# A change to a kernel

A Trainium2 kernel in Tile. Each change is traced through the code before it is run; then its result is given, and at the end why.

## The inputs

From the reference program:

~~~python
D_MODEL = 2048
BATCH = 1
SEQ = 1024
DEPTH = 1
CTX_LEN = 256
GRID_W = 64
N_DIR = 2
D_MIX = D_MODEL
SSD_WIDTH = D_MIX // 2
GDN_WIDTH = D_MIX - SSD_WIDTH
SSD_HEAD_DIM = 64
SSD_HEADS = SSD_WIDTH // SSD_HEAD_DIM
SSD_GROUPS = 2
SSD_HEADS_PER_GROUP = SSD_HEADS // SSD_GROUPS
SSD_STATE = 128
SSD_CONV_DIM = SSD_WIDTH + 2 * SSD_GROUPS * SSD_STATE
GDN_HEAD_DIM = 128
GDN_HEADS = GDN_WIDTH // GDN_HEAD_DIM
GDN_CONV_DIM = 3 * GDN_WIDTH
CONV_K = 5
CHUNK = 128
EPS = 1e-6
OFF_XBC = D_MIX
OFF_DT = OFF_XBC + SSD_CONV_DIM
OFF_QKV = OFF_DT + N_DIR * SSD_HEADS
OFF_BETA = OFF_QKV + GDN_CONV_DIM
OFF_ALPHA = OFF_BETA + N_DIR * GDN_HEADS
IN_DIM = OFF_ALPHA + N_DIR * GDN_HEADS
kernel_name = 'hybrid_ssd_gdn_prefix_dit'
_drawn_inputs = setup_inputs
def setup_inputs(seed: int = 0) -> dict:
    key = jax.random.key(seed)
    ks = jax.random.split(key, 20)
    f32 = jnp.float32
    def nrm(k, shape, s):
        return jax.random.normal(k, shape, f32) * s
    return {
        'x': nrm(ks[0], (BATCH, SEQ, D_MODEL), 1.0),
        'c': nrm(ks[1], (BATCH, D_MODEL), 1.0),
        'ctx': nrm(ks[2], (BATCH, CTX_LEN, D_MODEL), 1.0),
        'c_ctx': nrm(ks[3], (D_MODEL,), 1.0),
        'w_ada': nrm(ks[4], (DEPTH, D_MODEL, 3 * D_MODEL), 0.5 * D_MODEL ** -0.5),
        'b_ada': nrm(ks[5], (DEPTH, 3 * D_MODEL), 0.01),
        'pre_norm_w': 1.0 + nrm(ks[6], (DEPTH, D_MODEL), 0.05),
        'post_norm_w': 1.0 + nrm(ks[7], (DEPTH, D_MODEL), 0.05),
        'w_in': nrm(ks[8], (DEPTH, D_MODEL, IN_DIM), D_MODEL ** -0.5),
        'conv_ssd_w': nrm(ks[9], (DEPTH, CONV_K, SSD_CONV_DIM), CONV_K ** -0.5),
        'conv_ssd_b': nrm(ks[10], (DEPTH, SSD_CONV_DIM), 0.02),
        'conv_gdn_w': nrm(ks[11], (DEPTH, CONV_K, GDN_CONV_DIM), CONV_K ** -0.5),
        'ssd_a_log': jnp.log(jax.random.uniform(ks[12], (DEPTH, N_DIR, SSD_HEADS), f32, 1.0, 16.0)),
        'ssd_dt_bias': _dt_bias_init(ks[13], (DEPTH, N_DIR, SSD_HEADS)),
        'ssd_d': 1.0 + nrm(ks[14], (DEPTH, SSD_HEADS), 0.1),
        'ssd_norm_w': 1.0 + nrm(ks[15], (DEPTH, SSD_WIDTH), 0.05),
        'gdn_a_log': jnp.log(jax.random.uniform(ks[16], (DEPTH, N_DIR, GDN_HEADS), f32, 1.0, 16.0)),
        'gdn_dt_bias': _dt_bias_init(ks[17], (DEPTH, N_DIR, GDN_HEADS)),
        'gdn_norm_w': 1.0 + nrm(ks[18], (DEPTH, GDN_HEAD_DIM), 0.05),
        'w_out': nrm(ks[19], (DEPTH, D_MIX, D_MODEL), D_MIX ** -0.5),
    }
def setup_inputs(seed=0):
    import zlib
    import numpy as np
    out = dict(_drawn_inputs(seed))
    spreads = {}
    factors = {'ctx': 5.364,
     'c_ctx': 7.95,
     'b_ada': 4.902,
     'post_norm_w': 3.73,
     'conv_ssd_b': 7.994,
     'ssd_d': 4.766,
     'ssd_norm_w': 4.248,
     'gdn_norm_w': 7.333}
    for name, (base, spread) in spreads.items():
        noise = np.random.default_rng([zlib.crc32(name.encode()), seed]).standard_normal(out[name].shape)
        drawn = base * np.exp(spread * noise) if base else spread * noise
        out[name] = jnp.asarray(drawn.astype(out[name].dtype))
    for name, factor in factors.items():
        out[name] = (out[name] * factor).astype(out[name].dtype)
    return out
~~~

## The kernel

This version passes the check below. Parts that the changes do not touch are left out, as marked.

~~~python
from contextlib import ExitStack
import concourse.bass as bass
import concourse.tile as tile
from concourse import mybir
from concourse._compat import with_exitstack
F32 = mybir.dt.float32
F32R = mybir.dt.float32r
F16 = mybir.dt.float16
I32 = mybir.dt.int32
AF = mybir.ActivationFunctionType
ALU = mybir.AluOpType
P = 128
DM = 2048
KB = DM // P
KH = KB // 2
NL = 1024
NC = 256
T = NL + NC
NCH = T // P
NLC = NL // P
# ... lines 21 to 26 stand in the diff
EXP_BITS = 0x7F800000
OFF_XBC = 2048
OFF_DT = 3584
OFF_QKV = 3616
OFF_BETA = 6688
class Layer:
    def __init__(self, ctx, tc, a, out):
        self.ctx, self.tc, self.nc, self.a, self.out = ctx, tc, tc.nc, a, out
        self.pool = lambda name, bufs=1, **kw: ctx.enter_context(tc.tile_pool(name=name, bufs=bufs, **kw))
        self.const = self.pool("const")
        self.phase_pool = None
        self.psum = self.pool("psum", bufs=1, space=bass.MemoryType.PSUM)
        self.dram = self.pool("dram", space=bass.MemoryType.DRAM)
        self.ncopy = 0
    def phase(self, **tags):
        if self.phase_pool is not None:
            self.phase_pool.close()
        self.phase_pool = ExitStack()
        self.phase_tags = tags
        self.psm = self.phase_pool.enter_context(self.tc.tile_pool(name="psm", bufs=1, space=bass.MemoryType.PSUM,
                                                                   reuse_waits="tile"))
    def ps(self, tag="m"):
        return self.psm.tile([P, 512], F32, tag=tag, name="ps_" + tag, bufs=self.phase_tags[tag])
    def psd(self):
        return self.psum.tile([P, 512], F32, tag="d", name="ps_d", bufs=2)
    def pss(self):
        return self.psum.tile([P, 512], F32, tag="s", name="ps_s", bufs=1)
    def c(self, shape, name):
        return self.const.tile(shape, F32, tag=name, name=name)
    def m(self, shape, name):
        return self.mix.tile(shape, F32, tag=name, name=name)
    def transpose(self, out, in_):
        n = in_.shape[0]
        self.nc.tensor.transpose(out=out, in_=in_, identity=self.ident[:n, :n])
# ... lines 61 to 65 left out
        self.mneg = self.m([P, 2, P], "mneg")
# ... lines 67 to 78 left out
        self.ysq = self.c([P, 9], "ysq")
# ... lines 80 to 98 left out
    def inverse_of(self, pool, a, b):
        t = pool.tile([P, 1], F32, tag="inv", name="inv", bufs=6)
# ... lines 101 to 103 left out
    def params(self):
        nc, a = self.nc, self.a
        ld = self.ctx_start.enter_context(self.tc.tile_pool(name="ld", bufs=1, side="right"))
        r1 = ld.tile([112, P], F32, tag="r1", name="r1")
        r2 = ld.tile([81, P], F32, tag="r2", name="r2")
        r3 = ld.tile([120, P], F32, tag="r3", name="r3")
        rd = ld.tile([8, 2], F32, tag="rd", name="rd")
        rd2 = ld.tile([8, 2, 64], F32, tag="rd2", name="rd2")
# ... lines 112 to 119 left out
        q(out=r2[72:80], in_=a["ssd_norm_w"].rearrange("o (k p) -> (o k) p", p=P))
        q(out=r2[80:81], in_=a["gdn_norm_w"])
        q(out=r3, in_=a["conv_gdn_w"].rearrange("o t (k p) -> (o t k) p", p=P))
        q(out=rd, in_=a["ssd_d"].rearrange("o (b h) -> (o b) h", h=2))
        tn = ld.tile([32, P], F32, tag="tn", name="tn")
        nc.scalar.activation(out=tn, in_=r1[0:32], func=AF.Tanh, scale=0.5)
        nc.vector.scalar_tensor_tensor(out=tn, in0=tn, scalar=1.0, in1=r1[0:32], op0=ALU.add, op1=ALU.mult)
        nc.vector.tensor_scalar(out=r1[0:32], in0=tn, scalar1=0.5, scalar2=None, op0=ALU.mult)
        nc.vector.tensor_copy(out=rd2, in_=rd.unsqueeze(2).to_broadcast([8, 2, 64]))
        pt = self.ps()
        self.transpose(pt[:, 0:112], r1)
# ... lines 131 to 140 stand in the diff
        nc.gpsimd.memset(self.cw.bitcast(F32), 0.0)
        nc.vector.tensor_copy(out=self.cw[:, :, 0:4], in_=c4.bitcast(F32))
# ... lines 143 to 151 stand in the diff
        nc.vector.tensor_scalar(out=self.cw_ssd, in0=cols[:, 112:172], scalar1=0.5, scalar2=None, op0=ALU.mult)
        nc.vector.tensor_scalar(out=self.cb_ssd, in0=cols[:, 172:184], scalar1=0.5, scalar2=None, op0=ALU.mult)
        nc.vector.tensor_scalar(out=self.cw_gdn, in0=cols[:, 193:313], scalar1=0.5, scalar2=None, op0=ALU.mult)
    def ada_pool(self, st):
        return st.enter_context(self.tc.tile_pool(name="ada", bufs=2, side="right", reuse_waits="tile"))
    def start(self):
        nc, a = self.nc, self.a
        self.params()
        xs = ExitStack()
        ld = self.ada_pool(xs)
        xp = xs.enter_context(self.tc.tile_pool(name="xp", bufs=2, side="right"))
        U = self.U = self.utp.tile([P, KB, T], F32, tag="u", name="u")
        U16 = U.bitcast(F16)
        self.u16 = [[U16[:, k, i * T:(i + 1) * T] for k in range(KB)] for i in range(2)]
        self.x_tiles(xp)
        self.sh = self.st.tile([P, KB, 2], F32, tag="sh", name="sh", bufs=1)
        self.sc = self.st.tile([P, KB, 2], F32, tag="sc", name="sc", bufs=1)
# ... lines 169 to 171 left out
        for j2 in range(KB // 2):
            self.ada_block(ld, j2)
            for j in (2 * j2, 2 * j2 + 1):
                for m in zb:
                    for h in range(2):
                        nc.tensor.matmul(out=pz[m, h], lhsT=wt[m][j // KH][:, j % KH], rhs=U[:, j, h * 512:h * 512 + 512],
                                         start=(j == 0), stop=(j == KB - 1))
# ... lines 179 to 183 left out
    def u_split(self, ld):
        nc = self.nc
        ssq = ld.tile([P, 2], F32, tag="ssq", name="ssq", bufs=1)
        jk = ld.tile([P, KB * 2], F32, tag="jk", name="jk")
        for i, (src, f) in enumerate(((self.sc, (2.0 * DM) ** 0.5), (self.sh, 2.0 ** 0.5))):
            nc.scalar.activation(out=jk, in_=src.rearrange("p k s -> p (k s)"), func=AF.Square, scale=f * 1.01,
                                 accum_out=ssq[:, i:i + 1])
# ... lines 191 to 197 left out
    def x_tiles(self, ld):
        nc, a = self.nc, self.a
        for t in range(NCH):
# ... lines 201 to 203 left out
            ss = ld.tile([P, 4], F32, tag="ss", name="ss")
            r = ld.tile([P, 1], F32, tag="rx", name="rx")
            for g in range(4):
                jk = ld.tile([P, 512], F32, tag="jx", name="jx", bufs=1)
# ... lines 208 to 212 left out
            for g in range(4):
                pt = self.ps()
# ... lines 215 to 236 left out
    def gate_rows(self):
        st = ExitStack()
        ld = self.ada_pool(st)
# ... lines 240 to 248 left out
    def ada_block(self, ld, j2):
        nc = self.nc
        pt = self.pss()
        for i in range(2):
# ... lines 253 to 256 left out
            for q in range(2):
                self.transpose(pt[:, (2 * q + i) * 4:(2 * q + i) * 4 + 4], row[:, q * P:(q + 1) * P])
        pc = ld.tile([P, 4, 4], F32, tag="pc", name="pc")
        nc.vector.tensor_copy(out=pc.rearrange("p a b -> p (a b)"), in_=pt[:, 0:16])
        for q in range(2):
            j = 2 * j2 + q
            sh, sc = self.sh[:, j], self.sc[:, j]
            nc.vector.scalar_tensor_tensor(out=sh, in0=pc[:, 2 * q, 0:2], scalar=self.b_ada[:, j:j + 1],
                                           in1=pc[:, 2 * q, 2:4], op0=ALU.add, op1=ALU.add)
            nc.vector.scalar_tensor_tensor(out=sc, in0=pc[:, 2 * q + 1, 0:2], scalar=self.b_ada[:, KB + j:KB + j + 1],
                                           in1=pc[:, 2 * q + 1, 2:4], op0=ALU.add, op1=ALU.add)
            nc.vector.tensor_scalar(out=sc, in0=sc, scalar1=1.0, scalar2=self.pre_w[:, j:j + 1],
                                    op0=ALU.add, op1=ALU.mult)
            for s, lo, n in ((0, 0, NL), (1, NL, NC)):
                u = self.U[:, j, lo:lo + n]
                nc.vector.tensor_scalar(out=u, in0=u, scalar1=sc[:, s:s + 1], scalar2=sh[:, s:s + 1],
                                        op0=ALU.mult, op1=ALU.add)
    def w_raw(self, col, n=P, spare=False):
        out = []
        for h in range(2):
            if spare:
                w = self.w16_tile().bitcast(F32).rearrange("p a k n -> p (a k n)").rearrange("p (k n) -> p k n", n=P)
            else:
                w = self.w_tile()
            w = w[:, :, 0:n]
            self.w_load(w, h, col, 0, n)
            out.append(w)
        return out
    def w_load(self, w, h, col, o, n):
        src = self.a["w_in"][0, h * KH * P:(h + 1) * KH * P, col:col + n]
        self.nc.sync.dma_start(out=w[:, :, o:o + n], in_=src.rearrange("(k p) n -> p k n", p=P))
# ... lines 288 to 294 stand in the diff
        ssq = self.wp.tile([P, 2], F32, tag="wsq", name="wsq", bufs=4)
        for h in range(2):
            nc.scalar.activation(out=w16[h][:, 0], in_=w[h], func=AF.Square, accum_out=ssq[:, h:h + 1])
        t = self.scale_of(self.wp, ssq, 2)
        for h in range(2):
            nc.scalar.activation(out=w16[h][:, 0], in_=w[h], func=AF.Copy, scale=t)
            nc.vector.scalar_tensor_tensor(out=w16[h][:, 1], in0=w[h], scalar=t, in1=w16[h][:, 0],
                                           op0=ALU.mult, op1=ALU.subtract)
        return w16, self.inverse_of(self.wp, t, self.us)
    def w_pair(self, col):
        if self.ahead is None:
            self.ahead = (col, self.split(self.w_raw(col)))
        assert self.ahead[0] == col
        w = self.ahead[1]
        self.ahead = None
        i = self.plan.index(col)
        if i + 1 < len(self.plan):
            n = self.plan[i + 1]
            self.ahead = (n, self.split(self.w_raw(n)))
        return w
    def products(self, ps, w16, k, lo, n):
        for i, (a, b) in enumerate(((0, 0), (0, 1), (1, 0))):
            self.nc.tensor.matmul(out=ps, lhsT=w16[k // KH][:, a, k % KH], rhs=self.u16[b][k][:, lo:lo + n],
                                  start=(k == 0 and i == 0), stop=(k == KB - 1 and i == 2))
    def group(self, w16, lo, n):
        ps = self.psd()[:, 0:n]
        for k in range(KB):
            self.products(ps, w16, k, lo, n)
        return ps
    def z_evac(self, m, h, ps, inv):
        nc = self.nc
        t = self.tmp.tile([P, 512], F32, tag="t", name="t")
        f = 0.5
        if inv is not None:
            f = self.wp.tile([P, 1], F32, tag="hinv", name="hinv", bufs=4)
            nc.vector.tensor_scalar(out=f, in0=inv, scalar1=0.5, scalar2=None, op0=ALU.mult)
        nc.scalar.activation(out=t, in_=ps, func=AF.Tanh, scale=f)
        nc.vector.scalar_tensor_tensor(out=t, in0=t, scalar=1.0, in1=ps, op0=ALU.add, op1=ALU.mult)
        nc.scalar.activation(out=t, in_=t, func=AF.Copy, scale=f)
        nc.sync.dma_start(out=self.zd[m][:, h * 512:h * 512 + 512], in_=t)
    def z_blocks(self, ms):
        wt = {m: self.split(self.w_raw(m * P)) for m in ms}
        pz = {(m, h): self.psd() if i == 0 else self.ps() for i, m in enumerate(ms) for h in range(2)}
        for k in range(KB):
# ... lines 339 to 341 left out
        for m in ms:
            for h in range(2):
                self.z_evac(m, h, pz[m, h], wt[m][1])
    def z_block(self, m):
        w, inv = self.w_pair(m * P)
        for h in range(2):
            self.z_evac(m, h, self.group(w, h * 512, 512), inv)
    def conv_block(self, col, taps, bias, ctx_too, pool=None):
        nc = self.nc
        w, inv = self.w_pair(col)
# ... lines 352 to 358 stand in the diff
            if bias is None:
                nc.scalar.activation(out=o, in_=ps, func=AF.Copy, scale=taps[2])
            else:
                nc.scalar.activation(out=o, in_=ps, func=AF.Identity, scale=taps[2], bias=bias)
            o3 = o.rearrange("p (r c) -> p r c", c=rl)
            p3 = ps.rearrange("p (r c) -> p r c", c=rl)
            for tap in (0, 1, 3, 4):
                s = tap - 2
                lo_o, hi_o = max(0, -s), rl - max(0, s)
                nc.vector.scalar_tensor_tensor(out=o3[:, :, lo_o:hi_o], in0=p3[:, :, lo_o + s:hi_o + s],
                                               scalar=taps[tap], in1=o3[:, :, lo_o:hi_o],
                                               op0=ALU.mult, op1=ALU.add)
            t = self.tmp.tile([P, 512], F32, tag="t", name="t")
            nc.scalar.activation(out=t[:, 0:n], in_=o, func=AF.Tanh)
            nc.vector.scalar_tensor_tensor(out=o, in0=t[:, 0:n], scalar=1.0, in1=o, op0=ALU.add, op1=ALU.mult)
        return d
    def ssd_block(self, b, ctx_too=True, pool=None):
        taps = self.cw_ssd[:, b::12]
        return self.conv_block(OFF_XBC + b * P, taps, self.cb_ssd[:, b:b + 1], ctx_too, pool)
    def gdn_block(self, b, ctx_too=True):
        taps = self.cw_gdn[:, b::24]
        return self.conv_block(OFF_QKV + b * P, taps, None, ctx_too)
    def gates(self):
        nc, a = self.nc, self.a
        st = ExitStack()
        ld = st.enter_context(self.tc.tile_pool(name="gt", bufs=1, side="right", reuse_waits="tile"))
        t_ = lambda shape, name: ld.tile(shape, F32, tag=name, name=name)
# ... lines 386 to 389 left out
        w16, inv = self.split(w, 64)
# ... lines 391 to 397 left out
        for g, n in ((0, 8), (8, 2)):
            pt = self.ps()
# ... lines 400 to 408 left out
        be = t_([P, NCH, 16], "be")
# ... lines 410 to 412 left out
        N = NCH * 48
# ... lines 414 to 430 left out
        nc.vector.scalar_tensor_tensor(out=x, in0=x, scalar=0.0, in1=p, op0=ALU.max, op1=ALU.add)
        la = t_([P, NCH, 48], "la")
        nc.vector.tensor_tensor(out=la, in0=x, in1=neg.unsqueeze(1).to_broadcast([P, NCH, 48]), op=ALU.mult)
        self.gr = self.dram.tile([48, T], F32, tag="gr", name="gr")
        for d in range(2):
            rows = t_([48, T], f"rows{d}")
            for g, n in ((0, 4), (4, 4), (8, 2)):
                pt = self.ps()
                for i in range(n):
                    nc.tensor.matmul(out=pt[0:48, i * P:(i + 1) * P], lhsT=la[:, g + i], rhs=self.mask[:, d],
                                     start=True, stop=True)
                nc.scalar.copy(out=rows[:, g * P:(g + n) * P], in_=pt[0:48, 0:n * P])
            for lo in (16 * d, 32 + 8 * d):
                n = 16 if lo < 32 else 8
                nc.sync.dma_start(out=self.gr[lo:lo + n], in_=rows[lo:lo + n])
        pf, pb, pt = self.ps(), self.ps(), self.ps()
        for c in range(NCH):
            o = slice(c * 48, (c + 1) * 48)
            nc.tensor.matmul(out=pf[:, o], lhsT=self.mask[:, 0], rhs=la[:, c], start=True, stop=True)
            nc.tensor.matmul(out=pb[:, o], lhsT=self.mask[:, 1], rhs=la[:, c], start=True, stop=True)
            nc.tensor.matmul(out=pt[:, o], lhsT=self.ones, rhs=la[:, c], start=True, stop=True)
        G = self.G = self.m([P, 48, NCH], "G")
        for d, src in ((0, pf), (1, pb)):
            for lo, n in ((16 * d, 16), (32 + 8 * d, 8)):
                nc.vector.tensor_copy(out=G[:, lo:lo + n, :],
                                      in_=src[:, 0:480].rearrange("p (c j) -> p j c", j=48)[:, lo:lo + n, :])
        tot = pt[:, 0:480].rearrange("p (c j) -> p j c", j=48)
        self.eG = self.m([P, 48, NCH], "eG")
        wE = t_([P, 48, NCH], "wEt")
        self.wE = self.m([P, 16, NCH], "wE")
# ... lines 461 to 467 stand in the diff
        nc.vector.tensor_copy(out=self.wE, in_=wE[:, 32:48])
# ... lines 469 to 483 stand in the diff
            nc.scalar.activation(out=sq[:, 0:n * P], in_=src[:, g * P:(g + n) * P], func=AF.Square)
            for c in range(n):
                nc.tensor.matmul(out=pn[:, o + g + c:o + g + c + 1], lhsT=sq[:, c * P:(c + 1) * P],
                                 rhs=self.ones[:, 0:1], start=True, stop=True)
        nc.vector.tensor_scalar(out=nrm[:, 0:18], in0=pn[:, 0:18], scalar1=EPS, scalar2=None, op0=ALU.add)
        self.pow_(inv[:, 0:18], nrm[:, 0:18], self.mhalf)
        kn = t_([P, NCH], "kn")
        self.pow_(kn, nrm[:, 0:NCH], self.phalf)
# ... lines 492 to 535 stand in the diff
        Q = 2 * NCH
        ft = t_([P, NCH, 32], "ft")
        d1 = self.dram.tile([Q, 4, 32, 32], F32, tag="d1", name="d1", bufs=2)
        d2 = self.dram.tile([Q, 4, 32, 32], F32, tag="d2", name="d2", bufs=2)
        for b in range(4):
            s = slice(32 * b, 32 * b + 32)
# ... lines 542 to 557 stand in the diff
        nc.sync.dma_start(out=xc, in_=d2.rearrange("q b j i -> (b j) q i"))
        xt = t_([P, Q, 32], "xt")
        nc.vector.transpose(out=xt, in_=xc)
        f, g = slice(0, NCH), slice(NCH, Q)
        et = t_([P, NCH, 64], "et")
        for b in range(4):
            s = slice(32 * b, 32 * b + 32)
# ... lines 565 to 576 stand in the diff
        D = (xt[:, f], xc[:, g])
        DT = (xc[:, f], xt[:, g])
        for c in range(NCH):
            for d, r, s in pairs:
# ... lines 581 to 586 stand in the diff
            for d, r, s in (pairs[0], pairs[3]):
                nc.tensor.matmul(out=v3(p3)[B(s), c], lhsT=D[d][B(s), c], rhs=vt[B(s), c], start=True, stop=True)
        for d, r, s in pairs:
            nc.vector.tensor_copy(out=A[B(r), d, :, B(s)], in_=v3(pm)[B(r)])
        for d, r, s in (pairs[0], pairs[3]):
            o = 0 if d == 0 else 32
            nc.vector.tensor_copy(out=et[B(s), :, o:o + 32], in_=v3(p3)[B(s)])
        H = lambda b: slice(64 * b, 64 * b + 64)
        vt2 = t_([P, NCH, 64], "xc")
        for g0 in range(0, NCH, 5):
            pv = self.ps()
            p4 = pv[:, 0:320].rearrange("p (c i) -> p c i", i=64)
            for i in range(5):
                c = g0 + i
                for d, r, s in ((0, 0, 1), (1, 1, 0)):
                    nc.tensor.matmul(out=p4[H(s), i], lhsT=A[H(r), d, c, H(s)], rhs=et[H(r), c], start=True, stop=True)
            nc.scalar.copy(out=vt2[:, g0:g0 + 5], in_=p4)
            pm = self.ps()
            p5 = pm[:, 0:320].rearrange("p (c i) -> p c i", i=64)
            for i in range(5):
                c = g0 + i
                for d, r, s in ((0, 0, 1), (1, 1, 0)):
                    nc.tensor.matmul(out=p5[H(r), i], lhsT=vt2[H(s), c], rhs=A[H(s), d, c, H(s)], start=True, stop=True)
            for d, r, s in ((0, 0, 1), (1, 1, 0)):
                nc.vector.tensor_copy(out=A[H(r), d, g0:g0 + 5, H(s)], in_=p5[H(r)])
# ... lines 612 to 638 stand in the diff
                                                           in1=o[:, c], op0=ALU.mult, op1=ALU.add)
                        else:
                            nc.scalar.activation(out=o[:, c], in_=ps[:, P:2 * P], func=AF.Copy,
# ... lines 642 to 673 stand in the diff
        nc.vector.tensor_tensor(out=ss, in0=ss, in1=s2, op=ALU.mult)
        nc.vector.tensor_scalar(out=ss, in0=ss, scalar1=1.0 / (P * P), scalar2=EPS, op0=ALU.mult, op1=ALU.add)
# ... lines 676 to 694 stand in the diff
        R, PD = 4, 64
        hs = [slice(d * 16 + Q * R, d * 16 + Q * R + R) for d in range(2)]
        bc = lambda ap, n: ap.unsqueeze(2).to_broadcast([P, R, n])
        btok = t_([P, NCH, P], "btok")
        for g, n in ((0, 4), (4, 4), (8, 2)):
            pt = self.ps("y")
            for i in range(n):
                self.transpose(pt[:, i * P:(i + 1) * P], BT[:, (g + i) * P:(g + i + 1) * P])
            nc.scalar.copy(out=btok[:, g:g + n].rearrange("p c k -> p (c k)"), in_=pt[:, 0:n * P])
        h4 = lambda ap: ap.rearrange("p (r q) -> p r q", q=PD)
        yb = t_([P, NLC, R * PD], "yb")
        def xtok(c):
            px = self.ps("x")
            for b in range(2):
                self.transpose(px[:, b * P:(b + 1) * P], xT[b][:, c * P:(c + 1) * P])
            return h4(px[:, 0:2 * P])
        def state(d, c, px, H, first, ps):
            xd = t_([P, R, PD], f"xd{d}", bufs=2)
            nc.vector.tensor_tensor(out=xd, in0=px, in1=bc(self.dtw[:, hs[d], c], PD), op=ALU.mult)
# ... lines 714 to 719 left out
            else:
                nc.vector.tensor_tensor(out=Hn, in0=H, in1=bc(self.cd[:, hs[d], c], PD), op=ALU.mult)
                nc.vector.tensor_tensor(out=Hn, in0=h4(pst), in1=Hn, op=ALU.add)
            return Hn
        def off(d, c, H, po):
# ... lines 725 to 727 left out
        H = None
        for i, c in enumerate([9, 8, 7, 6, 5, 4, 3, 2, 1, 0]):
            ps = self.ps("z")
            if c < NLC:
                po = off(1, c, H, ps)
                nc.vector.tensor_tensor(out=h4(yb[:, c]), in0=h4(po), in1=bc(self.eG[:, hs[1], c], PD), op=ALU.mult)
            if i < NCH - 1:
                H = state(1, c, xtok(c), H, i == 0, ps)
        H = None
        for i, c in enumerate([8, 9, 0, 1, 2, 3, 4, 5, 6, 7]):
            px = xtok(c)
            ps = self.ps("z")
            if c < NLC:
# ... lines 741 to 763 left out
                po = off(0, c, H, ps)
# ... lines 765 to 768 left out
            if i < NCH - 1:
                H = state(0, c, px, H, i == 0, ps)
            if c < NLC:
                pt = self.ps("x")
# ... lines 773 to 779 left out
    def ssd_norm(self, g, hf, xT):
        nc, sp = self.nc, self.sp
        t_ = lambda shape, name, **kw: sp.tile(shape, F32, tag=name, name=name, **kw)
# ... lines 783 to 808 left out
        pb = self.ps("y")
# ... lines 810 to 842 left out
    def wo_prep(self, g):
# ... lines 844 to 847 left out
        for i, q in enumerate(qs):
# ... lines 849 to 855 left out
            jk = self.tmp.tile([P, 512], F32, tag="t", name="jkw").bitcast(F16)
            nc.scalar.activation(out=jk.rearrange("p (k n) -> p k n", n=WO), in_=raw[q], func=AF.Square,
                                 accum_out=ssq[:, i:i + 1])
# ... lines 859 to 871 left out
    def finish(self, first):
# ... lines 873 to 875 left out
        t_ = lambda shape, name, **kw: fp.tile(shape, F32, tag=name, name=name, **kw)
        ss = t_([P, NLC, 8], "sso")
        raw = [t_([P, DM], f"raw{t}") for t in range(NLC)]
        gp = t_([P, DM], "gp")
# ... lines 880 to 885 left out
        w16, inv, banks = first
        for g in range(NWO):
            if g + 1 < NWO:
                ahead = self.wo_prep(g + 1)
            for t in range(NLC):
# ... lines 891 to 896 left out
                jk = t_([P, WO], "jko", bufs=2)
                nc.scalar.activation(out=jk, in_=o, func=AF.Square, accum_out=ss[:, t, g:g + 1])
                if g == NWO - 1:
                    r = t_([P, 1], "ro", bufs=2)
                    nc.vector.tensor_reduce(out=r, in_=ss[:, t], axis=mybir.AxisListType.X, op=ALU.add)
                    nc.vector.tensor_scalar(out=r, in0=r, scalar1=1.0 / DM, scalar2=EPS, op0=ALU.mult, op1=ALU.add)
                    self.pow_(r, r, self.mhalf)
                    for s in (slice(0, NL), slice(NL, DM)):
                        x = t_([P, NL], "xo", bufs=2)
                        nc.sync.dma_start(out=x, in_=a["x"][0, t * P:(t + 1) * P, s])
                        o = raw[t][:, s]
                        nc.vector.scalar_tensor_tensor(out=o, in0=o, scalar=r, in1=gp[:, s], op0=ALU.mult, op1=ALU.mult)
                        nc.vector.tensor_tensor(out=x, in0=o, in1=x, op=ALU.add)
                        nc.sync.dma_start(out=self.out[0, t * P:(t + 1) * P, s], in_=x)
            if g + 1 < NWO:
                w16, inv = ahead
        st.close()
    def y_scale(self):
# ... lines 915 to 917 left out
        nc.scalar.activation(out=jk8, in_=self.ssd_nw, func=AF.Square, scale=(512.0 ** 0.5) * 1.01, accum_out=sq[:, 0:1])
        nc.vector.tensor_reduce(out=sq[:, 1:2], in_=self.ysq[:, 0:8], axis=mybir.AxisListType.X, op=ALU.add)
        self.ys = self.c([P, 1], "ys")
        self.nc.vector.tensor_copy(out=self.ys, in_=self.scale_of(self.wp, sq, 2))
    def build(self):
        tc = self.tc
        self.zd = [self.dram.tile([P, NL], F32, tag=f"zd{m}", name=f"zd{m}") for m in range(16)]
        self.yd = [self.dram.tile([P, NL], F32, tag=f"yd{m}", name=f"yd{m}") for m in range(16)]
        self.y2 = [self.dram.tile([P, 2, NL], F16, tag=f"y2{m}", name=f"y2{m}") for m in range(4)]
        self.yr = [self.dram.tile([P, NL], F32, tag=f"yr{m}", name=f"yr{m}") for m in range(8)]
        main = ExitStack()
        pool = lambda name, bufs: main.enter_context(tc.tile_pool(name=name, bufs=bufs))
        self.utp = self.pool("ut", 1)
# ... lines 931 to 942 stand in the diff
        off = dict(z=0, s=OFF_XBC, g=OFF_QKV)
        self.plan = [off[k] + m * P for k, m in steps if k in off]
        self.ahead = None
        self.ctx_start = ExitStack()
        self.st = self.ctx_start.enter_context(tc.tile_pool(name="st", bufs=2, side="right"))
        self.phase(m=5)
        self.constants()
        self.start()
# ... lines 951 to 970 stand in the diff
                    gp.close()
                    self.phase(x=2, y=2, z=1)
                    self.sp = sp.enter_context(tc.tile_pool(name="sp", bufs=1, side="right", reuse_waits="tile"))
            elif k == "Q":
                self.ssd_quarter(m, [blocks["s", 2 * m + b] for b in range(2)], blocks["s", 8 + m // 2], blocks["s", 10 + m // 2])
            elif k == "N":
                self.y_scale()
                for hf in range(2):
                    self.ssd_norm(0, hf, None)
            elif k == "Z":
                self.z_blocks([7])
            elif k == "F":
                self.y_load()
                w16, inv = self.wo_prep(0)
                for hf in range(2):
                    self.ssd_norm(1, hf, [blocks["s", 4 + b] for b in range(4)])
                banks = {}
                self.phase(m=5)
# ... lines 989 to 991 left out
        sp.close()
        main.close()
        self.finish((w16, inv, banks))
# ... lines 995 to 998 left out
_INS = ['x', 'c', 'ctx', 'c_ctx', 'w_ada', 'b_ada', 'pre_norm_w', 'post_norm_w', 'w_in', 'conv_ssd_w', 'conv_ssd_b',
        'conv_gdn_w', 'ssd_a_log', 'ssd_dt_bias', 'ssd_d', 'ssd_norm_w', 'gdn_a_log', 'gdn_dt_bias', 'gdn_norm_w',
# ... lines 1001 to 1017 left out
~~~

## The check

Each version is built for the chip and then run in the instruction-level simulator with its race detector on. The run must end, and the outputs must be finite and agree with the reference within bounds. A version can fail by a data race, a semaphore race, a deadlock, NaN or inf, wrong values, a read of memory that it has not written, or a refusal by the build. The simulator fills memory that was never written with NaN and refuses most reads of bytes that still belong to an earlier tile. Tile gives a tile its slot at its first write; tiles of one tag take their slots in the order in which the code first writes them, while other ready work may be reordered; a deadlock over slots is found when the kernel is built.

## Change 1, to the kernel above

~~~diff
--- before.py
+++ after.py
@@ -21,6 +21,8 @@
 ROW = 64
 EPS = 1e-6
 NWO = 8
+WB = 6
+CB = 5
 WO = DM // NWO
 NEG = -1.0e30
 TOP = 2.0 ** 14
@@ -131,10 +133,10 @@
         self.transpose(pt[:, 112:193], r2)
         self.transpose(pt[:, 193:313], r3)
         self.transpose(pt[:, 313:321], rd2.rearrange("p a b -> p (a b)"))
-        cols = self.c([P, 321], "cols")
+        cols = ld.tile([P, 321], F32, tag="cols", name="cols")
         nc.vector.tensor_copy(out=cols, in_=pt[:, 0:321])
         cc = cols[:, 0:32].rearrange("p (j k) -> p k j", j=2)
-        self.c4 = c4 = self.const.tile([P, KB, 4], F32R, tag="c4", name="c4")
+        self.c4 = c4 = ld.tile([P, KB, 4], F32R, tag="c4", name="c4")
         nc.vector.tensor_copy(out=c4[:, :, 0:2], in_=cc)
         nc.vector.tensor_tensor(out=c4[:, :, 2:4], in0=cc, in1=c4[:, :, 0:2].bitcast(F32), op=ALU.subtract)
         self.cw = ld.tile([P, KB, P], F32R, tag="cw", name="cw")
@@ -143,9 +145,12 @@
         self.b_ada = cols[:, 32:80]
         self.pre_w = cols[:, 80:96]
         self.post_w = cols[:, 96:112]
-        self.ssd_nw = cols[:, 184:192]
-        self.gdn_nw = cols[:, 192:193]
-        self.ssd_d = cols[:, 313:321]
+        kept = self.c([P, 17], "kept")
+        nc.vector.tensor_copy(out=kept[:, 0:9], in_=cols[:, 184:193])
+        nc.vector.tensor_copy(out=kept[:, 9:17], in_=cols[:, 313:321])
+        self.ssd_nw = kept[:, 0:8]
+        self.gdn_nw = kept[:, 8:9]
+        self.ssd_d = kept[:, 9:17]
         self.cw_ssd = self.c([P, 60], "cw_ssd")
         self.cb_ssd = self.c([P, 12], "cb_ssd")
         self.cw_gdn = self.c([P, 120], "cw_gdn")
@@ -288,7 +293,7 @@
     def w16_tile(self):
         return self.w_tile().rearrange("p k n -> p (k n)").bitcast(F16).rearrange("p (i k n) -> p i k n", i=2, n=P)
     def w_tile(self):
-        return self.wp.tile([P, KH, P], F32, tag="w", name="w", bufs=7)
+        return self.wp.tile([P, KH, P], F32, tag="w", name="w", bufs=WB)
     def split(self, w, n=P):
         nc = self.nc
         w16 = [self.w16_tile()[:, :, :, 0:n] for _ in range(2)]
@@ -352,7 +357,7 @@
         tp = self.wp.tile([P, 5], F32, tag="taps", name="taps", bufs=4)
         nc.vector.tensor_scalar(out=tp, in0=taps, scalar1=inv, scalar2=None, op0=ALU.mult)
         taps = [tp[:, t:t + 1] for t in range(5)]
-        d = (pool or self.cv).tile([P, T], F32, tag="cv", name="cv", bufs=6)
+        d = (pool or self.cv).tile([P, T], F32, tag="cv", name="cv", bufs=CB)
         for lo, n, rl in ((0, 512, ROW), (512, 512, ROW)) + (((NL, NC, NC),) if ctx_too else ()):
             ps = self.group(w, lo, n)
             o = d[:, lo:lo + n]
@@ -461,7 +466,6 @@
         self.cd = self.m([P, 48, NCH], "cd")
         self.dt = self.m([P, 32, NCH], "dt")
         self.dtw = self.m([P, 32, NCH], "dtw")
-        self.neG = self.m([P, 16, NCH], "neG")
         nc.scalar.activation(out=self.eG, in_=G, func=AF.Exp)
         nc.vector.tensor_tensor(out=wE, in0=tot, in1=G, op=ALU.subtract)
         nc.scalar.activation(out=wE, in_=wE, func=AF.Exp)
@@ -469,15 +473,13 @@
         nc.scalar.activation(out=self.cd, in_=tot, func=AF.Exp)
         nc.vector.tensor_copy(out=self.dt, in_=x[:, :, 0:32].rearrange("p c j -> p j c"))
         nc.vector.tensor_tensor(out=self.dtw, in0=self.dt, in1=wE[:, 0:32], op=ALU.mult)
-        nc.vector.tensor_scalar(out=self.neG, in0=self.eG[:, 32:48], scalar1=-1.0, scalar2=None, op0=ALU.mult)
         st.close()
-    def gdn_prep(self, h, qT, kT, vT):
+    def gdn_post(self, h, qT, kT, vT):
         nc, sp = self.nc, self.gp
         t_ = lambda shape, name, **kw: sp.tile(shape, F32, tag=name, name=name, **kw)
-        ktok = t_([P, NCH, P], "ktok")
         vr = vT.rearrange("p (c k) -> p c k", k=P)
         nrm = t_([P, 20], "nrm")
-        inv = t_([P, 20], "inv")
+        inv = t_([P, 20], "inv", bufs=3)
         pn = self.ps()
         for src, o, g, n in ((kT, 0, 0, 4), (kT, 0, 4, 4), (kT, 0, 8, 2), (qT, NCH, 0, 4), (qT, NCH, 4, 4)):
             sq = self.tmp.tile([P, 512], F32, tag="t", name="sq")
@@ -492,44 +494,53 @@
         ik2 = t_([P, NCH], "ik2")
         nc.vector.tensor_tensor(out=ik2, in0=inv[:, 0:NCH], in1=inv[:, 0:NCH], op=ALU.mult)
         pb = t_([P, 2, NCH], "pb")
-        pw = t_([P, 2, NCH], "pw")
+        pw = t_([P, 2, NCH], "pw", bufs=3)
+        nb = t_([P, 2, NCH], "nb", bufs=3)
         for d in range(2):
             nc.vector.tensor_tensor(out=pb[:, d], in0=self.beta[:, d * 8 + h], in1=ik2, op=ALU.mult)
-            nc.vector.tensor_tensor(out=pw[:, d], in0=pb[:, d], in1=self.wE[:, d * 8 + h], op=ALU.mult)
-        nb = t_([P, 2, NCH], "nb")
         nc.vector.tensor_scalar(out=nb, in0=pb, scalar1=-1.0, scalar2=None, op0=ALU.mult)
+        for d in range(2):
+            nc.vector.tensor_tensor(out=pw[:, d], in0=nb[:, d], in1=self.wE[:, d * 8 + h], op=ALU.mult)
+        vq = self.dram.tile([P, NCH, 2, P], F32, tag="vq", name="vq", bufs=3)
+        for g, n in ((0, 4), (4, 4), (8, 2)):
+            pt = self.ps()
+            for i in range(n):
+                self.transpose(pt[:, i * P:(i + 1) * P], vT[:, (g + i) * P:(g + i + 1) * P])
+            nc.vector.tensor_tensor(out=vr[:, g:g + n], in0=pt[:, 0:n * P].rearrange("p (c k) -> p c k", k=P),
+                                    in1=kn[:, g:g + n].unsqueeze(2).to_broadcast([P, n, P]), op=ALU.mult)
+        nc.sync.dma_start(out=vq[:, :, 0], in_=vr)
+        nc.sync.dma_start(out=vq[:, 0:NLC, 1], in_=qT[:, 0:NL].rearrange("p (c k) -> p c k", k=P))
+        return dict(kT=kT, vq=vq, inv=inv, pw=pw, nb=nb)
+    def decay(self, e, d, h, c):
+        nc = self.nc
+        nc.vector.scalar_tensor_tensor(out=e, in0=e, scalar=self.G[:, 32 + d * 8 + h, c:c + 1],
+                                       in1=self.mneg[:, d], op0=ALU.subtract, op1=ALU.min)
+    def gdn_prep(self, h, D):
+        nc, sp = self.nc, self.gp
+        t_ = lambda shape, name, **kw: sp.tile(shape, F32, tag=name, name=name, **kw)
+        kT = D["kT"]
+        D["ktok"] = ktok = t_([P, NCH, P], "ktok", bufs=2)
         for g, n in ((0, 4), (4, 4), (8, 2)):
             pt = self.ps()
             for i in range(n):
                 self.transpose(pt[:, i * P:(i + 1) * P], kT[:, (g + i) * P:(g + i + 1) * P])
             nc.scalar.copy(out=ktok[:, g:g + n].rearrange("p c k -> p (c k)"), in_=pt[:, 0:n * P])
-            pt = self.ps()
-            for i in range(n):
-                self.transpose(pt[:, i * P:(i + 1) * P], vT[:, (g + i) * P:(g + i + 1) * P])
-            nc.vector.tensor_tensor(out=vr[:, g:g + n], in0=pt[:, 0:n * P].rearrange("p (c k) -> p c k", k=P),
-                                    in1=kn[:, g:g + n].unsqueeze(2).to_broadcast([P, n, P]), op=ALU.mult)
-        at = t_([P, 2, NLC, P], "attn")
-        A = t_([P, 2, NCH, P], "A")
+        A = t_([P, 2, NCH, P], "A", bufs=2)
         for c in range(NCH):
             gb = t_([P, 2, P], "gb", bufs=2)
             nc.sync.dma_start(out=gb, in_=self.gr[32:48, c * P:(c + 1) * P].rearrange("(d h) t -> h d t", d=2)[h]
                               .partition_broadcast(P))
             for d in range(2):
-                nc.vector.scalar_tensor_tensor(out=gb[:, d], in0=gb[:, d], scalar=self.G[:, 32 + d * 8 + h, c:c + 1],
-                                               in1=self.mneg[:, d], op0=ALU.subtract, op1=ALU.min)
+                self.decay(gb[:, d], d, h, c)
             nc.scalar.activation(out=gb, in_=gb, func=AF.Exp)
             pk = self.ps()
             kc = kT[:, c * P:(c + 1) * P]
             nc.tensor.matmul(out=pk[:, 0:P], lhsT=kc, rhs=kc, start=True, stop=True)
-            if c < NLC:
-                nc.tensor.matmul(out=pk[:, P:2 * P], lhsT=kc, rhs=qT[:, c * P:(c + 1) * P], start=True, stop=True)
-                nc.vector.tensor_tensor(out=at[:, :, c], in0=gb,
-                                        in1=pk[:, P:2 * P].unsqueeze(1).to_broadcast([P, 2, P]), op=ALU.mult)
             for d in range(2):
-                nc.vector.scalar_tensor_tensor(out=A[:, d, c], in0=gb[:, d], scalar=nb[:, d, c:c + 1],
+                nc.vector.scalar_tensor_tensor(out=A[:, d, c], in0=gb[:, d], scalar=D["nb"][:, d, c:c + 1],
                                                in1=pk[:, 0:P], op0=ALU.mult, op1=ALU.mult)
         self.invert(A)
-        return dict(qT=qT, kT=kT, ktok=ktok, vr=vr, inv=inv, pb=pb, pw=pw, at=at, T=A)
+        D["T"] = A
     def invert(self, A):
         nc, sp = self.nc, self.gp
         t_ = lambda shape, name, **kw: sp.tile(shape, F32, tag=name, name=name, **kw)
@@ -542,16 +553,16 @@
             nc.vector.transpose(out=ft[s], in_=A[s, 0, :, s])
             nc.sync.dma_start(out=d1[NCH:, b].rearrange("q j i -> j q i"), in_=A[s, 1, :, s])
         nc.sync.dma_start(out=d1[0:NCH].rearrange("q b j i -> (b j) q i"), in_=ft)
-        X = t_([4 * Q, 32, 32], "b4", bufs=2)
+        X = t_([4 * Q, 32, 32], "X")
         tp = t_([4 * Q, 256], "tp")
         nc.sync.dma_start(out=X, in_=d1.rearrange("q b j i -> (q b) j i"))
         for k in range(1, 31):
             m = 31 - k
             t = tp[:, 0:m * k].rearrange("p (a b) -> p a b", b=k)
             sh = [4 * Q, m, k]
-            nc.vector.tensor_tensor(out=t, in0=X[:, k + 1:, k:k + 1].to_broadcast(sh),
+            nc.gpsimd.tensor_tensor(out=t, in0=X[:, k + 1:, k:k + 1].to_broadcast(sh),
                                     in1=X[:, k:k + 1, 0:k].to_broadcast(sh), op=ALU.mult)
-            nc.vector.tensor_tensor(out=X[:, k + 1:, 0:k], in0=X[:, k + 1:, 0:k], in1=t, op=ALU.add)
+            nc.gpsimd.tensor_tensor(out=X[:, k + 1:, 0:k], in0=X[:, k + 1:, 0:k], in1=t, op=ALU.add)
         nc.gpsimd.memset(X.rearrange("p a b -> p (a b)")[:, ::33], 1.0)
         nc.sync.dma_start(out=d2.rearrange("q b j i -> (q b) j i"), in_=X)
         xc = t_([P, Q, 32], "xc")
@@ -565,12 +576,12 @@
             nc.scalar.copy(out=A[s, 0, :, s], in_=xt[s, f])
             nc.scalar.copy(out=A[s, 1, :, s], in_=xc[s, g])
         nc.gpsimd.memset(et, 0.0)
-        nc.gpsimd.tensor_copy(out=et[0:32, :, 0:32], in_=xc[0:32, f])
-        nc.gpsimd.tensor_copy(out=et[32:64, :, 32:64], in_=xc[32:64, f])
-        nc.gpsimd.tensor_copy(out=et[64:96, :, 0:32], in_=xt[64:96, g])
-        nc.gpsimd.tensor_copy(out=et[96:128, :, 32:64], in_=xt[96:128, g])
+        nc.vector.tensor_copy(out=et[0:32, :, 0:32], in_=xc[0:32, f])
+        nc.vector.tensor_copy(out=et[32:64, :, 32:64], in_=xc[32:64, f])
+        nc.vector.tensor_copy(out=et[64:96, :, 0:32], in_=xt[64:96, g])
+        nc.vector.tensor_copy(out=et[96:128, :, 32:64], in_=xt[96:128, g])
         vt = t_([P, NCH, 32], "ft")
-        pv, pm, p3 = self.ps(), self.ps(), self.ps()
+        pv = self.ps()
         v3 = lambda ps: ps[:, 0:NCH * 32].rearrange("p (c i) -> p c i", i=32)
         B = lambda b: slice(32 * b, 32 * b + 32)
         pairs = [(0, 0, 1), (0, 2, 3), (1, 1, 0), (1, 3, 2)]
@@ -581,6 +592,7 @@
                 nc.tensor.matmul(out=v3(pv)[B(s), c], lhsT=A[B(r), d, c, B(s)], rhs=DT[d][B(r), c],
                                  start=True, stop=True)
         nc.scalar.copy(out=vt, in_=v3(pv))
+        pm, p3 = self.ps(), self.ps()
         for c in range(NCH):
             for d, r, s in pairs:
                 nc.tensor.matmul(out=v3(pm)[B(r), c], lhsT=vt[B(s), c], rhs=D[d][B(s), c], start=True, stop=True)
@@ -612,27 +624,45 @@
     def gdn_chain(self, h, D):
         nc, sp = self.nc, self.gp
         t_ = lambda shape, name, **kw: sp.tile(shape, F32, tag=name, name=name, **kw)
-        o = t_([P, NLC, P], "b4", bufs=2)
+        o = t_([P, NLC, P], "o")
         S = [None, None]
         order = ([8, 9] + list(range(8)), [9, 8] + list(range(7, -1, -1)))
         seen = set()
+        def ahead(d, c):
+            kc = D["kT"][:, c * P:(c + 1) * P]
+            vq = t_([P, 2, P], f"vq{d}", bufs=2)
+            if c >= NLC:
+                nc.sync.dma_start(out=vq[:, 0], in_=D["vq"][:, c, 0])
+                return kc, vq, None
+            nc.sync.dma_start(out=vq, in_=D["vq"][:, c])
+            at = t_([P, P], f"at{d}", bufs=2)
+            nc.sync.dma_start(out=at, in_=self.gr[32 + d * 8 + h, c * P:(c + 1) * P].partition_broadcast(P))
+            self.decay(at, d, h, c)
+            nc.scalar.activation(out=at, in_=at, func=AF.Exp)
+            pq = self.ps("k")
+            nc.tensor.matmul(out=pq[:, 0:P], lhsT=kc, rhs=vq[:, 1], start=True, stop=True)
+            nc.vector.tensor_tensor(out=at, in0=at, in1=pq[:, 0:P], op=ALU.mult)
+            return kc, vq, at
+        nxt = [ahead(d, order[d][0]) for d in range(2)]
         for step in range(NCH):
             for d in range(2):
                 c = order[d][step]
                 col = 32 + d * 8 + h
                 lat = c < NLC
-                kc = D["kT"][:, c * P:(c + 1) * P]
+                kc, vq, at = nxt[d]
+                if step + 1 < NCH:
+                    nxt[d] = ahead(d, order[d][step + 1])
                 ps = self.ps(f"c{d}")
                 if step == 0:
-                    r = D["vr"][:, c]
+                    r = vq[:, 0]
                 else:
                     nc.tensor.matmul(out=ps[:, 0:P], lhsT=kc, rhs=S[d], start=True, stop=True)
                     if lat:
-                        nc.tensor.matmul(out=ps[:, P:2 * P], lhsT=D["qT"][:, c * P:(c + 1) * P], rhs=S[d],
+                        nc.tensor.matmul(out=ps[:, P:2 * P], lhsT=vq[:, 1], rhs=S[d],
                                          start=True, stop=True)
                     r = t_([P, P], f"r{d}")
-                    nc.vector.scalar_tensor_tensor(out=r, in0=ps[:, 0:P], scalar=self.neG[:, d * 8 + h, c:c + 1],
-                                                   in1=D["vr"][:, c], op0=ALU.mult, op1=ALU.add)
+                    nc.vector.scalar_tensor_tensor(out=r, in0=ps[:, 0:P], scalar=self.eG[:, col, c:c + 1],
+                                                   in1=vq[:, 0], op0=ALU.mult, op1=ALU.subtract)
                     if lat:
                         if c in seen:
                             nc.vector.scalar_tensor_tensor(out=o[:, c], in0=ps[:, P:2 * P], scalar=self.eG[:, col, c:c + 1],
@@ -642,32 +672,33 @@
                                                  scale=self.eG[:, col, c:c + 1])
                 px = ps[:, 2 * P:3 * P]
                 nc.tensor.matmul(out=px, lhsT=D["T"][:, d, c], rhs=r, start=True, stop=True)
-                x = t_([P, P], f"x{d}", bufs=2)
+                x = t_([P, P], f"r{d}")
                 xw = t_([P, P], f"xw{d}", bufs=1)
                 last = step == NCH - 1
                 if not last:
                     nc.vector.tensor_scalar(out=xw, in0=px, scalar1=D["pw"][:, d, c:c + 1], scalar2=None, op0=ALU.mult)
                 if lat:
-                    nc.scalar.activation(out=x, in_=px, func=AF.Copy, scale=D["pb"][:, d, c:c + 1])
+                    nc.scalar.activation(out=x, in_=px, func=AF.Copy, scale=D["nb"][:, d, c:c + 1])
                 if not last:
                     pS = ps[:, 3 * P:4 * P]
                     nc.tensor.matmul(out=pS, lhsT=D["ktok"][:, c], rhs=xw, start=True, stop=True)
                     Sn = t_([P, P], f"S{d}", bufs=2)
                     if step == 0:
-                        nc.vector.tensor_copy(out=Sn, in_=pS)
+                        nc.vector.tensor_scalar(out=Sn, in0=pS, scalar1=-1.0, scalar2=None, op0=ALU.mult)
                     else:
                         nc.vector.scalar_tensor_tensor(out=Sn, in0=S[d], scalar=self.cd[:, col, c:c + 1],
                                                        in1=pS, op0=ALU.mult, op1=ALU.add)
                     S[d] = Sn
                 if lat:
                     po = ps[:, 2 * P:3 * P]
-                    nc.tensor.matmul(out=po, lhsT=D["at"][:, d, c], rhs=x, start=True, stop=True)
+                    nc.tensor.matmul(out=po, lhsT=at, rhs=x, start=True, stop=True)
                     nc.vector.tensor_tensor(out=o[:, c], in0=po, in1=o[:, c], op=ALU.add)
                     seen.add(c)
         ss = t_([P, NLC], "ss")
-        jk = t_([P, P], "tp")
         for c in range(NLC):
-            nc.scalar.activation(out=jk, in_=o[:, c], func=AF.Square, accum_out=ss[:, c:c + 1])
+            if c % 4 == 0:
+                jk = self.tmp.tile([P, 512], F32, tag="t", name="jk")
+            nc.scalar.activation(out=jk[:, c % 4 * P:(c % 4 + 1) * P], in_=o[:, c], func=AF.Square, accum_out=ss[:, c:c + 1])
         s2 = t_([P, NLC], "s2")
         iq = D["inv"][:, NCH:NCH + NLC]
         nc.vector.tensor_tensor(out=s2, in0=iq, in1=iq, op=ALU.mult)
@@ -676,19 +707,21 @@
         self.pow_(ss, ss, self.mhalf)
         nc.vector.tensor_tensor(out=ss, in0=ss, in1=iq, op=ALU.mult)
         nc.vector.tensor_scalar(out=ss, in0=ss, scalar1=P ** -0.5, scalar2=None, op0=ALU.mult)
-        z = t_([P, NL], "b4", bufs=2)
-        nc.sync.dma_start(out=z, in_=self.zd[8 + h])
+        y2 = t_([P, 2], "y2")
         for g in range(2):
-            pt = self.ps()
+            s = slice(g * 512, g * 512 + 512)
+            z = self.tmp.tile([P, 512], F32, tag="t", name="z")
+            nc.sync.dma_start(out=z, in_=self.zd[8 + h][:, s])
+            pt = self.ps(f"c{g}")
             for i in range(4):
                 c = 4 * g + i
                 nc.scalar.activation(out=o[:, c], in_=o[:, c], func=AF.Copy, scale=ss[:, c:c + 1])
                 self.transpose(pt[:, i * P:(i + 1) * P], o[:, c])
-            zs = z[:, g * 512:g * 512 + 512]
-            nc.vector.scalar_tensor_tensor(out=zs, in0=pt, scalar=self.gdn_nw, in1=zs, op0=ALU.mult, op1=ALU.mult)
-        jk = t_([P, NL], "b4", bufs=2)
-        nc.scalar.activation(out=jk, in_=z, func=AF.Square, accum_out=self.ysq[:, h:h + 1])
-        nc.sync.dma_start(out=self.yd[8 + h], in_=z)
+            nc.vector.scalar_tensor_tensor(out=z, in0=pt, scalar=self.gdn_nw, in1=z, op0=ALU.mult, op1=ALU.mult)
+            nc.sync.dma_start(out=self.yd[8 + h][:, s], in_=z)
+            nc.scalar.activation(out=o[:, 4 * g:4 * g + 4].rearrange("p c k -> p (c k)"), in_=z, func=AF.Square,
+                                 accum_out=y2[:, g:g + 1])
+        nc.vector.tensor_tensor(out=self.ysq[:, h:h + 1], in0=y2[:, 0:1], in1=y2[:, 1:2], op=ALU.add)
     def ssd_quarter(self, Q, xT, BT, CT):
         nc, sp = self.nc, self.sp
         t_ = lambda shape, name, **kw: sp.tile(shape, F32, tag=name, name=name, **kw)
@@ -931,12 +964,12 @@
         self.wp = self.pool("wp", 2)
         self.tmp = self.pool("tmp", 2)
         self.mix = pool("mix", 1)
-        gdn = lambda h: [("g", 8 + h), ("g", 16 + h), ("g", h)]
+        gdn = lambda h: [("g", 8 + h), ("g", 16 + h), ("g", h), ("V", h)]
         z = lambda *ms: [("z", m) for m in ms]
-        fill = {0: [12, 13], 1: [14, 15], 2: [0, 1], 3: [2, 3], 4: [], 5: [], 6: [], 7: []}
-        steps = gdn(0)
+        fill = {0: [12], 1: [13], 2: [14], 3: [15], 4: [0], 5: [1], 6: [2], 7: [3]}
+        steps = gdn(0) + [("P", 0)] + gdn(1)
         for h in range(8):
-            steps += [("M", h)] + (gdn(h + 1) if h < 7 else []) + z(*fill[h])
+            steps += [("C", h)] + ([("P", h + 1)] if h < 7 else []) + (gdn(h + 2) if h < 6 else []) + z(*fill[h])
         s_ = lambda *bs: [("s", b) for b in bs]
         steps += s_(8, 10, 0, 1) + [("Q", 0)] + s_(2, 3) + [("Q", 1)] + s_(9, 11, 4, 5) + [("N", 0)] + [("Q", 2)] + s_(6, 7)
         steps += [("Q", 3)] + z(4, 5, 6) + [("Z", 0), ("F", 0)]
@@ -951,20 +984,24 @@
         self.cv = pool("cv", 5)
         self.z_blocks([10, 11])
         self.gates()
-        blocks = {}
+        blocks, heads = {}, {}
         gp, sp = ExitStack(), ExitStack()
         for k, m in steps:
             if k == "g":
                 blocks[m] = self.gdn_block(m, ctx_too=m >= 8)
             elif k == "z":
                 self.z_block(m)
-            elif k == "M":
+            elif k == "V":
                 if m == 0:
                     self.gate_rows()
                     self.ctx_start.close()
-                    self.phase(m=3, c0=1, c1=1)
+                    self.phase(m=2, c0=1, c1=1, k=1)
                     self.gp = gp.enter_context(tc.tile_pool(name="gp", bufs=1, side="right", reuse_waits="tile"))
-                self.gdn_chain(m, self.gdn_prep(m, blocks[m], blocks[8 + m], blocks[16 + m]))
+                heads[m] = self.gdn_post(m, blocks[m], blocks[8 + m], blocks[16 + m])
+            elif k == "P":
+                self.gdn_prep(m, heads[m])
+            elif k == "C":
+                self.gdn_chain(m, heads[m])
             elif k == "s":
                 blocks["s", m] = self.ssd_block(m, ctx_too=m // 2 != 5)
                 if m == 8:
~~~

### Trace

1. The diff, in order.
 - Constants `WB = 6` and `CB = 5` appear.
 - `cols` and `c4` move from `const` to `ld`, and a new const tile `kept` [P,17] takes columns 184:193 and 313:321.
 - Tag "w" goes from 7 buffers to WB, and tag "cv" from 6 to CB.
 - `neG` is dropped.
 - `gdn_prep` splits into `gdn_post` (norms, v scaling, DRAM tile "vq") and `gdn_prep` (ktok, A, invert). `decay` is new.
 - `invert`: X gets its own tag, the substitution moves to GpSimd, the `et` copies move to Vector, and `pm`, `p3` are taken later.
 - `gdn_chain`: `ahead` loads vq and builds `at` through PSUM tag "k". Signs change, and x shares tag `r{d}`. The tail uses tmp tiles and banks c0/c1.
 - `build`: steps V, P, C replace M, the fill is respread, and the phase becomes m=2, c0, c1, k=1.

2. `kept`: 9 columns from 184:193 and 8 from 313:321 fill 0:9 and 9:17, and the three views 0:8, 8:9, 9:17 match. `cw_ssd`, `cb_ssd` and `cw_gdn` are separate const tiles. `b_ada`, `pre_w` and `post_w` remain views of `cols`, which lives until `ctx_start.close()`. `ada_block` runs before that, and `gate_rows()` precedes the close in branch "V". Whether `post_w` is read later lies in lines left out.

3. Tag "w" with 6 slots. In `w_pair`, the current pair holds two w16 tiles, the look-ahead raw load holds two, and its split holds two: six. The raws go free after the split's reads. At the next call the older w16 pair has had all its matmuls issued, so two slots come back before they are needed. `z_blocks([10, 11])` peaks at two w16 from the first block plus four: also six. This closes at equality; `wo_prep`'s use of slots is left out.

4. Signs in the chain. nb = -pb and pw = -pb·wE. For step > 0, `op0=ALU.mult, op1=ALU.subtract` gives r = eG·kS - v, the negative of the old r, so px·pw and px·nb restore the sign. At step 0, r = vq[:,0] = +v, so xw is negative, and `scalar1=-1.0` on Sn repairs it. Step 0 has c = 8 or 9, hence `lat` is false and no x is formed. The algebra closes.

5. Does x sharing tag `r{d}` (one slot) lock? r's only reader is the px matmul, and x is written from px. The next r is written after the po matmul has read x. At steps 0 and 1 x has no write and takes no slot. No cycle.

6. `ahead` in step s writes vq of step s+1 into the slot of s-1 (bufs=2), whose readers were all emitted in step s-1; `at{d}` goes likewise. For c ≥ 8 only `vq[:, 0]` is loaded and only that half is read. DRAM vq: plane 0 is written for 10 chunks and plane 1 for 0:8, exactly what is read. In the code V2 follows C0, so at most two heads are live besides the one being written.

7. PSUM: d=2, s=1, m=2, c0=1, c1=1, k=1 total 8 banks. In `invert`, pv and pm take the two m slots, and p3 waits for `nc.scalar.copy(out=vt, in_=v3(pv))`, emitted before. In `gdn_post`, pn is held while no other m tile is taken. This closes.

8. GpSimd now runs `tensor_tensor` on X and tp, both SBUF on 80 partitions; the Trainium skill bars that engine from PSUM. The following memset is on the same engine over X, and each of 80 partitions stays within its own core's share. The `et` memset (GpSimd) before the Vector copies is a tracked cross-engine dependency.

9. Tag "cv" in the GDN part, now 5 slots. Before V1, live tiles are k0 (held until C0), k1, v1, q1: four, v0 and q0 being free after V0. At head 2: k1, k2, v2, q2, with k0 freed by C0. Five suffices there.

10. Tag "cv" in the SSD part, which the diff's shrink also reaches. `blocks["s", m] = self.ssd_block(m, ctx_too=m // 2 != 5)` passes no pool, so each block is a "cv" tile. The steps are `s_(8, 10, 0, 1) + [("Q", 0)] + s_(2, 3) + [("Q", 1)] + s_(9, 11, 4, 5) + [("N", 0)] + [("Q", 2)] + s_(6, 7)` and then `("Q", 3)`.
 - First quarters: 8, 10, 0, 1 take four slots and 2 takes the fifth. Block 3 waits for 0 or 1, released by Q0, since N passes `None` rather than those blocks. That closes.
 - Second quarters: after Q1, 8, 10, 2, 3 go. Blocks 9, 11, 4, 5 take four slots. Q2 uses 4, 5, 9, 11. Block 6 takes the fifth.

11. Can block 7 get a slot? Q3 is called with `blocks["s", 2 * m + b]` = 6, 7, and with `8 + m // 2` = 9 and `10 + m // 2` = 11, so 9, 11 and 6 stay until Q3. Blocks 4 and 5 are passed on in step F: `self.ssd_norm(1, hf, [blocks["s", 4 + b] for b in range(4)])`, run after Q3. The body using xT is partly left out, but the four tiles handed over, against `None` for group 0, show them accessed there. So 9, 11, 4, 5, 6 fill all five slots when block 7 is first written.

12. Who would free one? 9, 11 and 6 need Q3's reads, and Q3 reads block 7. 4 and 5 need F, whose `ssd_norm` for group 1 comes after Q3's results. Block 7's first write therefore waits on a release that depends on block 7. Reordering cannot help, because the edges are data or, for block 9, slots of tag "y" whose tiles need block 7's data. With the former 6 slots the count 9, 11, 4, 5, 6, 7 fitted exactly.

13. Remaining tail: z and jk are tmp tiles with two slots each consumed in turn, and `ysq[:, h]` is summed from both y2 columns. No fault there. The space total of all pools open beside gp cannot be formed from the printed lines.

14. Forecast: the only fault met is the slot cycle on "cv" at block 7, independent of schedule and found when the build allocates slots. It rests on group 1's norm touching blocks 4 and 5, which its call shows. A refusal for space remains a lesser possibility.

Verdict before the run: it deadlocks (chance of passing: 12 in 100).

### Result

The version deadlocked.

~~~text
DeadlockException: Deadlock detected!
Tile cv_19822 (needed by I-19872, InstActivation from kernel.py::367) is waiting for a slot of tag 'cv' (without tag= or offset=, a tile's tag is its name) of pool 'cv' (bufs=5); all of that tag's slots are held by cv_18208, cv_18406, cv_18547, cv_18745, cv_19624.
Tile w_20511 (needed by I-20514, InstActivation from kernel.py::302) is waiting for a slot of tag 'w' (without tag= or offset=, a tile's tag is its name) of pool 'wp' (bufs=6); all of that tag's slots are held by w_19602, w_19603, w_19800, w_19801, w_20507, w_20509.
Tile ps_d_19937 (needed by I-19938, InstMatmult from kernel.py::322) is waiting for a slot of tag 'd' of pool 'psum' (bufs=2); all of that tag's slots are held by ps_d_19823, ps_d_19880.
Tile ps_y_20247 (needed by I-20248, InstMatmult from kernel.py::785) is waiting for a slot of tag 'y' of pool 'psm' (bufs=2); all of that tag's slots are held by ps_y_20153, ps_y_20200.
Tile E_20235 (needed by I-20236, InstDMACopy from kernel.py::776) is waiting for a slot of tag 'E' (without tag= or offset=, a tile's tag is its name) of pool 'sp' (bufs=2); all of that tag's slots are held by E_20141, E_20188.
Tile ps_x_20034 (needed by I-20035, InstMatmult from kernel.py::62) is waiting for a slot of tag 'x' of pool 'psm' (bufs=2); all of that tag's slots are held by ps_x_20013, ps_x_20022.
If the tiles on a line above must be live at the same time, raise bufs= for their tag or give some of them another tag.
  line 1051, in kernel: with _tile.TileContext(nc) as tc:
~~~

## Trying a fix

Steps 10 to 12 found this. `cv_19822` is block 7; `cv_18208`, `cv_18406`, `cv_18547`, `cv_18745`, `cv_19624` are blocks 9, 11, 4, 5, 6. `CB = 5` set it off. One slot in pool `sp`, open only after `gp` closes, spares the GDN part.

~~~diff
--- before.py
+++ after.py
@@ -358,5 +358,5 @@
         nc.vector.tensor_scalar(out=tp, in0=taps, scalar1=inv, scalar2=None, op0=ALU.mult)
         taps = [tp[:, t:t + 1] for t in range(5)]
-        d = (pool or self.cv).tile([P, T], F32, tag="cv", name="cv", bufs=CB)
+        d = (pool or self.cv).tile([P, T], F32, tag="cv", name="cv", bufs=1 if pool else CB)
         for lo, n, rl in ((0, 512, ROW), (512, 512, ROW)) + (((NL, NC, NC),) if ctx_too else ()):
             ps = self.group(w, lo, n)
@@ -1004,5 +1004,5 @@
                 self.gdn_chain(m, heads[m])
             elif k == "s":
-                blocks["s", m] = self.ssd_block(m, ctx_too=m // 2 != 5)
+                blocks["s", m] = self.ssd_block(m, ctx_too=m // 2 != 5, pool=self.sp if m == 7 else None)
                 if m == 8:
                     gp.close()
~~~

Block 7 gets its own slot, so its writes, Q3 and group 1's norm can follow; the waits on `w`, `d`, `x`, `y` and `E` should clear with it. The slot adds 5120 bytes per partition to `sp`, which the smaller `cv` gave back, and `w` gave 4096 more. The main risk is a later fault the deadlock hid, likely six `w` slots in `wo_prep`, or wrong values in the rewritten chain. Chance of passing: 77 in 100.

The patched version passed the check.

The patched version passed in the simulator and was not run on a chip. The pass confirms that block 7's missing slot was the whole deadlock: with `WB = 6` kept, the other waits cleared, and neither feared later fault appeared. The patch cures the cycle without added order. It gives up the slot saved on "cv" only while `sp` is open. `CB = 6` would also supply the slot, but for the GDN part too; it was not tried, and whether it fits in space is not shown.

## Why change 1 failed

The rule that decides the case is in the message: a tile waits while "all of that tag's slots are held". A slot comes back only after the last use of its tile, so a tile deadlocks when each holder's release depends on that tile's own write. Before the change, `bufs=6` on tag "cv" gave the second pair of quarters exactly the slots they need.

On a chip. The build stops while the instructions are being ordered, so no program exists and nothing reaches a chip.

On a chip. The build stops while the instructions are being ordered, so no program exists and nothing reaches a chip.

The trace in hindsight. The forecast was right, and steps 10 to 12 decided it. Step 13's "two slots each" is false: z and jk share tag "t" of `tmp`, two slots between them; nothing follows from it. Step 6's "all emitted in step s-1" is not exact: the `pq` matmul that reads `vq[:, 1]` is emitted inside `ahead`, one step sooner; its conclusion stands, as every reader still comes before the slot's next write in the code. That blocks 4 and 5 are still read in step F rested on the call, as the body of `ssd_norm` is partly left out; the message's five holders bear it out. The use of `post_w` and the slots of `wo_prep` were left open; the pass of the patched version, which keeps `WB = 6` and `cols` in `ld`, shows no fault there. The space doubt is settled for the patched version, which built.

To carry over. When a change lowers `bufs` of a shared tag, list for every user of that tag, not just the rewritten part, the tiles still awaiting a later reader at each first write; here the untouched SSD steps needed all six slots.
